# A change to a kernel

A Trainium2 kernel in Tile. Each change is traced through the code before it is run; then its result is given, and at the end why.

## The inputs

From the reference program:

~~~python
D_MODEL = 2048
BATCH = 1
SEQ = 256
DEPTH = 1
LRU_WIDTH = D_MODEL
LRU_HEADS = 16
LRU_HEAD_DIM = LRU_WIDTH // LRU_HEADS
CONV_W = 4
LRU_C = 8.0
HEAD_DIM = 128
N_Q_HEADS = 16
N_KV_HEADS = 4
GQA_GROUP = N_Q_HEADS // N_KV_HEADS
WINDOW = 128
ATTN_WIDTH = N_Q_HEADS * HEAD_DIM
KV_WIDTH = N_KV_HEADS * HEAD_DIM
N_BRANCHES = 2
C_IN = 2 * LRU_WIDTH + ATTN_WIDTH + 2 * KV_WIDTH + N_BRANCHES * D_MODEL
SPLITS = tuple(np.cumsum([LRU_WIDTH, LRU_WIDTH, ATTN_WIDTH, KV_WIDTH, KV_WIDTH]).tolist())
FFN_HIDDEN = int(math.ceil(8 * D_MODEL / 3 / 256) * 256)
N_MOD = 6
EPS = 1e-6
kernel_name = "hybrid_rglru_swa_sink_adaln_block"
_drawn_inputs = setup_inputs
def setup_inputs(seed: int = 0) -> dict:
    key = jax.random.key(seed)
    ks = jax.random.split(key, 24)
    f32 = jnp.float32
    def nrm(k, shape, scale):
        return jax.random.normal(k, shape, f32) * scale
    a0 = jax.random.uniform(ks[11], (DEPTH, LRU_WIDTH), f32, 0.9, 0.999)
    p0 = a0 ** (1.0 / LRU_C)
    lru_lambda = jnp.log(p0) - jnp.log1p(-p0)
    return {
        "x": nrm(ks[0], (BATCH, SEQ, D_MODEL), 1.0),
        "c": nrm(ks[1], (BATCH, D_MODEL), 1.0),
        "ada_w": nrm(ks[2], (DEPTH, D_MODEL, N_MOD * D_MODEL), D_MODEL ** -0.5),
        "ada_b": nrm(ks[3], (DEPTH, N_MOD * D_MODEL), 0.01),
        "norm1_g": 1.0 + nrm(ks[4], (DEPTH, D_MODEL), 0.02),
        "w_in": nrm(ks[5], (DEPTH, D_MODEL, C_IN), D_MODEL ** -0.5),
        "b_in": nrm(ks[6], (DEPTH, C_IN), 0.01),
        "conv_w": nrm(ks[7], (DEPTH, CONV_W, LRU_WIDTH), CONV_W ** -0.5),
        "conv_b": nrm(ks[8], (DEPTH, LRU_WIDTH), 0.01),
        "lru_wa": nrm(ks[9], (DEPTH, LRU_HEADS, LRU_HEAD_DIM, LRU_HEAD_DIM), LRU_HEAD_DIM ** -0.5),
        "lru_ba": nrm(ks[10], (DEPTH, LRU_WIDTH), 0.01),
        "lru_wx": nrm(ks[12], (DEPTH, LRU_HEADS, LRU_HEAD_DIM, LRU_HEAD_DIM), LRU_HEAD_DIM ** -0.5),
        "lru_bx": nrm(ks[13], (DEPTH, LRU_WIDTH), 0.01),
        "lru_lambda": lru_lambda,
        "sinks": nrm(ks[14], (DEPTH, N_Q_HEADS), 0.5),
        "w_lru_out": nrm(ks[15], (DEPTH, LRU_WIDTH, D_MODEL), LRU_WIDTH ** -0.5),
        "w_attn_out": nrm(ks[16], (DEPTH, ATTN_WIDTH, D_MODEL), ATTN_WIDTH ** -0.5),
        "w_o": nrm(ks[17], (DEPTH, D_MODEL, D_MODEL), D_MODEL ** -0.5),
        "norm2_g": 1.0 + nrm(ks[18], (DEPTH, D_MODEL), 0.02),
        "w_ffn_in": nrm(ks[19], (DEPTH, D_MODEL, 2 * FFN_HIDDEN), D_MODEL ** -0.5),
        "w_ffn_out": nrm(ks[20], (DEPTH, FFN_HIDDEN, D_MODEL), FFN_HIDDEN ** -0.5),
        "final_g": 1.0 + nrm(ks[21], (D_MODEL,), 0.02),
    }
def setup_inputs(seed=0):
    import zlib
    import numpy as np
    out = dict(_drawn_inputs(seed))
    spreads = {}
    factors = {'ada_b': 2.782,
     'norm1_g': 4.259,
     'b_in': 4.816,
     'conv_b': 5.821,
     'lru_ba': 40.35,
     'lru_bx': 27.97,
     'sinks': 7.97,
     'norm2_g': 4.583,
     'final_g': 7.701}
    for name, (base, spread) in spreads.items():
        noise = np.random.default_rng([zlib.crc32(name.encode()), seed]).standard_normal(out[name].shape)
        drawn = base * np.exp(spread * noise) if base else spread * noise
        out[name] = __import__('jax').numpy.asarray(drawn.astype(out[name].dtype))
    for name, factor in factors.items():
        out[name] = (out[name] * factor).astype(out[name].dtype)
    return out
~~~

## The kernel

This version passes the check below. Parts that the changes do not touch are left out, as marked.

~~~python
import math
from contextlib import ExitStack
import concourse.bass as bass
import concourse.tile as tile
from concourse import mybir
from concourse.masks import make_identity
from concourse._compat import with_exitstack
F32 = mybir.dt.float32
F32R = mybir.dt.float32r
AF = mybir.ActivationFunctionType
ALU = mybir.AluOpType
AX = mybir.AxisListType
PSUM = bass.MemoryType.PSUM
P = 128
D = 2048
S = 256
NK = D // P
HID = 5632
NH = HID // P
EPS = 1e-6
NEG = -1.0e30
QK = 128 ** -0.5
CH = 1024
V_C, V_N1, V_N2 = 0, 16, 32
V_BIN = 48
V_CW = V_BIN + 88
V_CB = V_CW + 64
V_BA, V_BX, V_LAM = V_CB + 16, V_CB + 32, V_CB + 48
V_ADA = V_CB + 64
V_SINK = V_ADA + 96
NV = V_SINK + 16
SL_U, SL_LG, SL_Q, SL_K, SL_V, SL_GL, SL_GA = 0, 4, 8, 12, 13, 14, 18
ADA_T = (0, 1, 2, 3, 4)
AHEAD, N_HI, N_LO, N_ADA, N_B4 = 6, 4, 3, 2, 25
N_H = 8
N_K = 1
N_WARM = (6, 15, 5)
N_WARM_2 = (2, 5)
N_PIECES, N_F, K_FIRST = 3, 4, 2
H_0 = 2.0
H_US = 0.07
AHEAD_T = 2.5
SLACK = (2.0, 2.0)
LATE = 1.0
T_START = (31.0, 33.0)
N_MADE, N_HOLD = 5, 4
N_SUM = (11, 8)
SEVEN = (6, 10, 12, 14, 18, 22, 24, 26, 30, 34)
SEVEN_1, SLAB_7, LAST_7 = (4, 6, 10, 12), 1, 2
TURNS = "--77-77-77-77-77--"
EARLY = NH - 2 * N_HOLD
ALL_M = 7
N_SPARE = 5
T_PE, T_DVE, T_ACT, T_DMA = 2.62 / 1024, 1.13 / 1024, 0.95 / 1024, 1.46 / 1024
@with_exitstack
def hybrid_layer(
    ctx: ExitStack, tc, vecs, x_t, x_r, ada_k, ada_t, ada_g, w_in, bv_row, bm_row, lru_w, w_lru, w_att, w_o,
    w_f1, w_f2a, w_f2d, w_f2b, w_f2c, fg_row, out,
):
    nc = tc.nc
    ctx.enter_context(tc.manual_schedule())
    const = ctx.enter_context(tc.tile_pool(name="const", bufs=1))
    wp = ctx.enter_context(tc.tile_pool(name="wp", bufs=1))
    bp = ctx.enter_context(tc.tile_pool(name="bp", bufs=N_B4 + N_H))
    ap_ = ctx.enter_context(tc.tile_pool(name="ap", bufs=1))
    sp = ctx.enter_context(tc.tile_pool(name="sp", bufs=2))
    ps = ctx.enter_context(tc.tile_pool(name="ps", bufs=8, space=PSUM))
    dp = ctx.enter_context(tc.tile_pool(name="dp", bufs=1, space=bass.MemoryType.DRAM))
    used = {"b4": 0, "m": 0}
    room = {"b4": N_B4 - 1, "m": 4}
    def free(b4=0, m=0):
        used["b4"] -= b4
        used["m"] -= m
    def b4(name, dt=F32, shape=(4, S)):
        used["b4"] += 1
        return bp.tile([P, *shape], dt, tag="b4", name=name)
    def h_tiles(name):
        ts = [bp.tile([P, 2, 2, S], F32R, tag="b4", name=f"{name}{i}") for i in range(N_H)]
        return [[ts[kt // 2][:, kt % 2, i, :] for i in range(2)] for kt in range(NK)]
    def sum_bank(name):
        return ps.tile([P, 512], F32, tag="bank", name=name)
    def wtile(name):
        return ps.tile([P, 2, S], F32, tag="bank", name=name)
    def mtile(name):
        used["m"] += 1
        return sum_bank(name)
    def f32(ap):
        return ap.bitcast(F32)
    def rows(t):
        return slice(t * P, (t + 1) * P)
    def early_root():
        nc.scalar.activation(sp.tile([P, 1], F32, tag="st", name="early"), eps_t, AF.Sqrt)
    vec = const.tile([P, NV], F32, name="vec")
    nc.sync.dma_start(vec, vecs)
    def load_x(name):
        ts = []
        for q in range(4):
            t = b4(f"{name}{q}")
            nc.sync.dma_start(t, x_t[:, 4 * q:4 * q + 4, :])
            ts.append(t)
        return ts
    xT = load_x("xT")
    first = [b4(f"ak{i}", F32, (NK // 2, P)) for i in range(2)]
    for i in range(2):
        nc.sync.dma_start(first[i], ada_k[i])
    ones = const.tile([P, P], F32, name="ones")
    nc.vector.memset(ones, 1.0)
    eps_t = const.tile([P, 1], F32, name="eps_t")
    nc.vector.memset(eps_t, EPS)
    ident = const.tile([P, P], F32, name="ident")
    make_identity(nc, ident)
    def keep_warm(n, of_w=False):
        warm = in_rows_of(wtile("warm")) if of_w else mtile("warm")
        for _ in range(n):
            nc.tensor.matmul(warm[:, 0:P], lhsT=ones, rhs=ones, start=True, stop=True)
        free(m=0 if of_w else 1)
    keep_warm(N_WARM[0])
    cact = const.tile([P, NK], F32, name="cact")
    nc.scalar.activation(cact, vec[:, V_C:V_C + NK], AF.Silu)
    early_root()
    crow = ap_.tile([P, D], F32, tag="pal", name="crow")
    c_ps = []
    for i in range(4):
        cs = slice(i * 512, (i + 1) * 512)
# ... lines 125 to 131 left out
    def squares(q):
        for h in ((slice(0, 4),) if q < 3 else (slice(0, 2), slice(2, 4))):
            nc.scalar.activation(sqx[q][:, h, :], xT[q][:, h, :], AF.Square)
        a = sqx[q]
        for n in (2, 1):
            nc.vector.tensor_tensor(a[:, 0:n, :], a[:, 0:n, :], a[:, n:2 * n, :], op=ALU.add)
        if q in (1, 2):
            nc.vector.tensor_tensor(a[:, 0, :], a[:, 0, :], sqx[q - 1][:, 0, :], op=ALU.add)
    def c_rows(a, b):
        for i in range(a, b):
            nc.vector.tensor_copy(crow[:, i * 512:(i + 1) * 512], c_ps[i])
            free(m=1)
# ... lines 144 to 152 left out
    def sum_first(a, b):
        for k in range(a, b):
            nc.tensor.matmul(
                sc_ps, lhsT=cact[:, k:k + 1].broadcast_to([P, P]), rhs=first[k // 8][:, k % 8, :],
                start=k == 0, stop=k == NK - 1,
            )
    clock = {"pe": 0.0, "dve": 0.0, "act": 0.0, "dma": 0.0, "slack": SLACK[0]}
    def charge(dve=0.0, act=0.0):
        clock["dve"] = max(clock["dve"], clock["pe"]) + dve
        clock["act"] = max(clock["act"], clock["pe"]) + act
    def load_time(cols):
        clock["dma"] = max(clock["dma"], clock["pe"]) + cols * T_DMA
        return clock["dma"] + 2
    posts = []
    streams = []
    sides = []
    def run_posts():
        for g in list(posts):
            try:
                charge(*next(g))
            except StopIteration:
                posts.remove(g)
    class Side:
        def __init__(self, gen, most=1):
            self.gen, self.most = gen, most
            self.cost = next(gen)
        def fits(self):
            c = self.cost
            return all(n == 0 or used[k] + n <= room[k] for k, n in zip(("b4", "m"), c[2:4])) and (len(c) < 5 or c[4]())
        def advance(self, force=False):
            if self.cost is None or not (force or self.fits()):
                return False
            charge(*self.cost[:2])
            self.cost = next(self.gen, None)
            return True
        def finish_to(self, there):
            while not there():
                assert self.advance(True)
        def finish(self, meanwhile):
            while self.cost is not None:
                if not self.advance():
                    clock["pe"] += 1
                    meanwhile()
    def run_sides(end):
        for s in sides:
            for _ in range(s.most):
                if s.cost is None:
                    break
                if max(clock["dve"], clock["pe"]) + s.cost[0] > end + clock["slack"]:
                    if s.fits():
                        return
                    break
                if max(clock["act"], clock["pe"]) + s.cost[1] > end + clock["slack"] or not s.advance():
                    break
    class Item:
        def __init__(self, src, cols, mm, post=None, keep=False, weight=1, used=None, before=()):
            self.src, self.cols, self.mm, self.post, self.keep, self.weight = src, cols, mm, post, keep, weight
            self.used, self.before = slice(*(used or (0, cols))), list(before)
            self.sums = None
    items = []
    live = {}
    at = {"fill": 0, "add": 0, "load": 0, "made": 0, "hi": 0, "lo": 0}
    def do_sum(j):
        def do(i):
            if items[i].sums is not None:
                items[i].sums[j]()
                load_time(CH)
        return do
    def do_load(i):
        src, cols = items[i].src, items[i].cols
        if callable(src):
            live[i] = [None, None, None, 0.0]
            return
        raw = wp.tile([P, CH], F32, tag="raw", name=f"raw{i}", bufs=AHEAD - 1)
        cs = items[i].used
        nc.sync.dma_start(raw[:, cs], src)
        live[i] = [raw, None, None, load_time(cs.stop - cs.start)]
    def do_made(i):
        src = items[i].src
        if callable(src):
            clock["dve"] = max(clock["dve"], live[i - 1][3])
            live[i][0], t = src(i)
            charge(t, 0)
            live[i][3] = clock["dve"]
    def do_hi(i):
        cs, keep = items[i].used, items[i].keep
        if keep:
            hi = b4(f"hi{i}", F32R, (CH,))
        else:
            hi = wp.tile([P, CH], F32R, tag="hi", name=f"hi{i}", bufs=N_HI)
        nc.scalar.copy(hi[:, cs], live[i][0][:, cs])
        clock["act"] = max(clock["act"], live[i][3])
        charge(0, (cs.stop - cs.start) * T_ACT)
        live[i][1], live[i][3] = hi, clock["act"]
    def do_lo(i):
        cs, keep = items[i].used, items[i].keep
        if keep:
            lo = b4(f"lo{i}", F32R, (CH,))
        else:
            lo = wp.tile([P, CH], F32R, tag="lo", name=f"lo{i}", bufs=N_LO)
        raw, hi = live[i][0], live[i][1]
        nc.vector.tensor_tensor(lo[:, cs], raw[:, cs], f32(hi[:, cs]), op=ALU.subtract)
        clock["dve"] = max(clock["dve"], live[i][3])
        charge((cs.stop - cs.start) * T_DVE, 0)
        live[i][2], live[i][3] = lo, clock["dve"]
    def upto(what, fn, n):
        while at[what] < min(n, len(items)):
            fn(at[what])
            at[what] += 1
    def step(i):
# ... lines 263 to 273 left out
        for stage in it.before:
            charge(*stage())
        for h in streams:
            h.fetch()
        _, hi, lo, t = live.pop(i)
        clock["pe"] = max(clock["pe"], t)
        end = clock["pe"] + it.cols * T_PE * it.weight
        it.mm(hi, lo)
        run_sides(end)
        clock["pe"] = end
        if it.post is not None:
            posts.append(it.post())
    def in_rows_of(bank):
        return bank.rearrange("p j n -> p (j n)")
    def mm3(ps, l, r, start, stop):
        (lh, ll), (rh, rl) = l, r
        nc.tensor.matmul(ps, lhsT=lh, rhs=rh, start=start, stop=False, skip_group_check=True)
        nc.tensor.matmul(ps, lhsT=lh, rhs=rl, start=False, stop=False, skip_group_check=True)
        nc.tensor.matmul(ps, lhsT=ll, rhs=rh, start=False, stop=stop, skip_group_check=True)
    def add_slab(slab, name, act, k0, k1, post, in_rows=False, before=None, late=0):
        banks = []
        def products(a, b):
            def go(hi, lo):
                if a == k0 + late and before is not None:
                    before()
                if a == k0:
                    banks.extend(wtile(f"{name}_{k0}_{i}") for i in range(2))
                parts = [(kt, f) for kt in range(a, b) for f in range(2 if in_rows else 4)]
                if b == k1:
                    parts.sort(key=lambda p: p[1])
                for kt, f in parts:
                    first, last = kt == k0, kt == k1 - 1
                    ah, al = act(kt)
                    c0 = (kt - a) * 512
                    if in_rows:
                        w = (hi[:, c0:c0 + 512], lo[:, c0:c0 + 512])
                        mm3(banks[f].rearrange("p j n -> p (j n)"), (ah[:, rows(f)], al[:, rows(f)]), w, first, last)
                    else:
                        cs = slice(c0 + f * P, c0 + (f + 1) * P)
                        mm3(banks[f // 2][:, f % 2, :], (hi[:, cs], lo[:, cs]), (ah, al), first and f % 2 == 0, last)
            return go
        for a in range(k0, k1, 2):
            b = min(a + 2, k1)
            items.append(Item(
                slab[:, a * 512:b * 512], (b - a) * 512, products(a, b), (lambda: post(banks)) if b == k1 else None,
            ))
    SUMS = 4
    def seven(loads, block, by_k, act, bank, begin, end, post=None):
        got = {}
        where = {(k, n): (k, n * 512) if by_k else (n, k * 512) for k in range(2) for n in range(2)}
        def products(*jobs):
            def go(hi, lo):
                for a, c0, to in jobs:
                    shared = to in "pqru"
                    w = [h[:, c0:c0 + 512] for h in (hi, lo)]
                    mm3(bank(to), act(a), w, begin and shared, end and shared)
            return go
        def fill():
            x = got["x"] = wp.tile([P, CH], F32, tag="araw", name="wx", bufs=N_ADA)
            for j in range(2):
                nc.gpsimd.dma_start(x[:, j * 512:(j + 1) * 512], block(0, 1))
        def add():
            for j in range(2):
                nc.gpsimd.dma_start(got["x"][:, j * 512:(j + 1) * 512], block(j, j), accum_op=ALU.add)
        def first(i):
            return got["x"], 0
        def second(i):
            def raw(*kn):
                l, c0 = where[kn]
                return live[i - 3 + l][0][:, c0:c0 + 512]
            y = b4("wy", F32, (CH,))
            free(b4=1)
            nc.vector.tensor_tensor(y[:, 0:512], got["x"][:, 0:512], raw(1, 1), op=ALU.add)
            nc.vector.tensor_tensor(y[:, 512:], y[:, 0:512], raw(1, 0), op=ALU.add)
            return y, 1.3
        plain = ((0, (0, 0), "p"), (1, (1, 0), "00"), (6, (1, 1), "01"))
        for l in range(2):
            jobs = [(a, where[kn][1], to) for a, kn, to in plain if where[kn][0] == l]
            cs = [where[kn][1] for _, kn, _ in plain if where[kn][0] == l]
            used = (min(cs), max(cs) + 512)
            items.append(Item(
                loads[l][:, slice(*used)], CH, products(*jobs), weight=0.25 * len(jobs), used=used,
            ))
        items.append(Item(first, CH, products((3, 0, "r"), (5, 512, "u")), weight=0.5))
        items[-1].sums = fill, add
        items.append(Item(second, CH, products((4, 0, "q"), (2, 512, "10")), post, weight=0.5))
    def sums_of(to, a11, a12, a21, a22):
        s1, s2, s3, s4 = (to[:, i, :] for i in range(SUMS))
        nc.vector.tensor_tensor(s1, a21, a22, op=ALU.subtract)
        nc.vector.tensor_tensor(s3, a11, a21, op=ALU.subtract)
        nc.vector.tensor_tensor(s2, s1, a11, op=ALU.subtract)
        nc.vector.tensor_tensor(s4, a12, s2, op=ALU.add)
    modc = const.tile([P, 6, NK], F32, name="modc")
    class Halves:
        def __init__(self, srcs):
            self.srcs, self.got, self.n, self.own = srcs, [], 0, 0
            self.spare, self.limit, self.ahead = lambda: False, len(srcs), AHEAD_T
        def fetch(self):
            while self.n < min(len(self.srcs), self.limit) and clock["dma"] < clock["pe"] + self.ahead:
                if self.own < N_ADA:
                    t = wp.tile([P, CH], F32, tag="araw", name=f"aw{self.n}", bufs=N_ADA)
                    self.own += 1
                    kind = "own"
                elif self.spare():
                    t = b4(f"aw{self.n}", F32, (CH,))
                    kind = "b4"
                else:
                    return
                nc.sync.dma_start(t, self.srcs[self.n])
                self.n += 1
                self.got.append((t, kind, load_time(CH)))
        def here(self):
            return bool(self.got) and self.got[0][2] < clock["pe"] + LATE
        def take(self):
            t, kind, _ = self.got.pop(0)
            if kind == "own":
                self.own -= 1
            else:
                free(b4=1)
            return t
    cols_done = set()
    def ada_cols(todo, halves):
        yield 0, 0
        for group in todo:
            for j in range(2):
                for m, kt in group:
                    v = V_ADA + m * NK + kt
                    dst = modc[:, m, kt:kt + 1]
                    if not halves.got:
                        halves.fetch()
                    yield CH * T_DVE + 0.1, 0, 0, 0, halves.here
                    r = halves.take()
# ... lines 406 to 408 left out
                    )
                    halves.fetch()
            for m, kt in group:
                if m in (1, 4):
# ... lines 413 to 416 left out
    def hact(kt):
        while kt not in h_done:
            if not hmod.advance() and not ada.advance():
                clock["pe"] += 1
                halves.fetch()
        return h[kt]
    normed = set()
    h_done = set()
    def x_norm(kt, n):
        x = xT[kt // 4][:, kt % 4:kt % 4 + n, :]
        nc.vector.tensor_tensor(x, x, rx.unsqueeze(1).broadcast_to([P, n, S]), op=ALU.mult)
        normed.update(range(kt, kt + n))
    hx = {}
    def h_f32(kt):
        tj = hx[kt] = sp.tile([P, S], F32, tag="t2", name=f"hx{kt}")
        nc.scalar.activation(
            tj, xT[kt // 4][:, kt % 4, :], AF.Identity, bias=modc[:, 0, kt:kt + 1], scale=modc[:, 1, kt:kt + 1],
        )
    def h_low(kt):
        nc.vector.tensor_tensor(h[kt][1], hx[kt], f32(h[kt][0]), op=ALU.subtract)
        h_done.add(kt)
# ... lines 438 to 458 left out
        free(b4=4)
        make_mask()
    START = [s + g for g in range(4) for s in (SL_U, SL_LG)] + [SL_K, SL_V] + list(range(SL_Q, SL_Q + 4))
# ... lines 462 to 489 left out
    def piece_ready(i):
        def before():
            if i == N_PIECES - 1:
                sides[:0] = mix
                halves.spare = lambda: False
                clock["slack"] = SLACK[1]
        return before
    bvb = []
    def load_bias():
        bvb.append(b4("bvb", F32, (512,)))
        nc.sync.dma_start(bvb[0], bv_row.partition_broadcast(P))
    class First:
        def __init__(self, slabs):
            self.slabs, self.w, self.banks = slabs, {}, []
        def load(self, kt):
            for n, s in enumerate(self.slabs):
                if n % 2 == 0:
                    t = b4(f"wf{kt}{n}", F32, (2, 512))
                self.w[kt, n] = t[:, n % 2, :]
                nc.sync.dma_start(t[:, n % 2, :], w_in[s][:, kt * 512:(kt + 1) * 512])
# ... lines 510 to 522 left out
        def post(self, n):
            for _ in start_post(0, self.slabs[n])(self.banks[n]):
                pass
            if n > 1:
                free(m=2)
# ... lines 528 to 550 left out
    def ada_rows():
        got = Halves([ada_g[kt, :, j * CH:(j + 1) * CH] for kt in range(NK) for j in range(2)])
        got.spare = lambda: len(got.got) - got.own < N_SPARE
# ... lines 554 to 556 left out
        pa = ap_.tile([P, D], F32, tag="pal", name="pa")
# ... lines 558 to 579 left out
    nsp = const.tile([P, NK], F32, name="nsp")
    psp = const.tile([P, NK], F32, name="psp")
    def decay(_):
        lam = vec[:, V_LAM:V_LAM + NK]
        e_ = sp.tile([P, NK], F32, tag="sm", name="e_")
        z_ = sp.tile([P, NK], F32, tag="sm2", name="z_")
        w_ = sp.tile([P, NK], F32, tag="sm3", name="w_")
# ... lines 587 to 629 left out
        waiting = []
        def sigmoids():
            for ps, dst, i, vb in waiting:
                for j in range(2):
                    h = 4 * g + 2 * i + j
                    nc.scalar.activation(dst[:, 2 * i + j, :], ps[:, j, :], AF.Sigmoid, bias=vec[:, vb + h:vb + h + 1])
            waiting.clear()
            free(m=2)
# ... lines 638 to 649 left out
        free(b4=1)
# ... lines 651 to 674 left out
        free(b4=5)
# ... lines 676 to 681 left out
        free(b4=1)
        y_hi[g], y_lo[g] = yh, yl
    masks = []
    def make_mask():
        mask = sp.tile([P, 256], F32, tag="rx", name="mask", bufs=1)
        masks.append(mask)
        nc.vector.memset(mask, 0.0)
        nc.gpsimd.affine_select(
            out=mask[:, 0:P], in_=mask[:, 0:P], compare_op=ALU.is_gt, fill=NEG, base=0,
            pattern=[[1, P]], channel_multiplier=-1,
        )
        nc.gpsimd.affine_select(
            out=mask[:, P:256], in_=mask[:, P:256], compare_op=ALU.is_ge, fill=NEG, base=0,
            pattern=[[-1, P]], channel_multiplier=1,
        )
    at_hi, at_lo = {}, {}
    def attention(g):
# ... lines 699 to 703 left out
        for blk in range(2):
# ... lines 705 to 727 left out
            mx = sp.tile([P, 4], F32, tag="mx", name=f"mx{g}{blk}")
            nm = sp.tile([P, 4], F32, tag="nm", name=f"nm{g}{blk}")
            den = sp.tile([P, 4], F32, tag="den", name=f"den{g}{blk}")
            es = sp.tile([P, 4], F32, tag="es", name=f"es{g}{blk}")
# ... lines 732 to 753 left out
            for kb in range(blk + 1):
                pT = sp.tile([P, 512], F32, tag="t2", name=f"pT{g}{blk}{kb}")
# ... lines 756 to 769 left out
        free(b4=2)
        at_hi[g], at_lo[g] = oh, ol
    def mixers(todo):
        for f, g in todo:
            yield from f(g)
    gl, m_hi, m_lo = {}, {}, {}
    bias = {}
    def load_gate_bias(s):
        def before():
            bias[s] = sp.tile([P, 512], F32, tag="bm", name=f"bm{s}", bufs=1)
            nc.sync.dma_start(bias[s], bm_row[(s - SL_GL) * 512:(s - SL_GL + 1) * 512].partition_broadcast(P))
        return before
    def gate_post(s, i, to):
        def post(banks):
            dst, b = b4(f"gate{s}", F32, (2, 512)), bias.pop(s)
            for t in range(2):
                nc.vector.tensor_tensor(dst[:, t, :], in_rows_of(banks[t]), b, op=ALU.add)
            yield 1.4, 0
            nc.scalar.activation(dst, dst, AF.Sigmoid)
            to[i] = dst
            yield 0, 1.1
        return post
    def gated(banks, g):
        for t in range(2):
            nc.vector.tensor_tensor(g[:, t, :], in_rows_of(banks[t]), g[:, t, :], op=ALU.mult)
    def lru_post(s):
        def post(banks):
            if s == 3:
                free(b4=8)
                halves.spare = lambda: len(halves.got) - halves.own < N_SPARE and (
                    len(at_lo) == 4 or used["b4"] + 4 <= room["b4"]
                )
            gated(banks, gl[s])
            yield 1.4, 0
        return post
    def turned(rows_, name):
        pts = [mtile(f"{name}{i}").rearrange("p (j n) -> p j n", n=S) for i in range(2)]
        for j in range(4):
            for t in range(2):
                nc.tensor.transpose(pts[j // 2][:, j % 2, rows(t)], rows_[:, t, j * P:(j + 1) * P], ident)
        return pts
    def parts_of(pts, hi, lo):
        for i in range(2):
            nc.scalar.copy(hi[:, 2 * i:2 * i + 2, :], pts[i])
        yield 0, 1.2
        for i in range(2):
            nc.vector.tensor_tensor(lo[:, 2 * i:2 * i + 2, :], pts[i], f32(hi[:, 2 * i:2 * i + 2, :]), op=ALU.subtract)
        free(m=2)
        yield 1.4, 0
    def att_post(s):
        def post(banks):
            gated(banks, ga[s])
            yield 1.4, 0
            nc.vector.tensor_tensor(ga[s], ga[s], gl[s], op=ALU.add)
            yield 1.13, 0
            yield 0, 0
            pts = turned(ga[s], f"mt{s}")
            yield 0, 0
            mh, ml = b4(f"mh{s}", F32R), b4(f"ml{s}", F32R)
            yield from parts_of(pts, mh, ml)
            m_hi[s], m_lo[s] = mh, ml
            free(b4=2)
        return post
    def force(g):
        return any([m.advance() for m in mix])
    def of(his, los, until=None):
        def act(kt):
            g = kt // 4
            while until is not None and g not in los:
                assert until(g), (used, [x.cost for x in mix])
            while until is None and g not in los:
                run_posts()
            return his[kt // 4][:, kt % 4, :], los[kt // 4][:, kt % 4, :]
        return act
# ... lines 844 to 852 left out
    g1d = dp.tile([NK, P], F32, name="g1d")
    def gate_rows():
        while not {(2, kt) for kt in range(NK)} <= cols_done:
            ada.advance(True)
        ps = mtile("g1_ps")
        nc.tensor.transpose(ps[0:NK, 0:P], modc[:, 2, :], ident)
        row = sp.tile([P, S], F32, tag="t2", name="g1_row")
        nc.scalar.copy(row[0:NK, 0:P], ps[0:NK, 0:P])
        free(m=1)
# ... lines 862 to 869 left out
    x1d = dp.tile([S, D], F32, name="x1d")
    xr, x1T, pts = [], {}, {}
    ss2 = const.tile([P, 2, 4], F32, name="ss2")
    def load_rows(s):
        def before():
            xr.append(b4(f"xr{s}", F32, (2, 512)))
            nc.sync.dma_start(xr[s], x_r[:, s * 512:(s + 1) * 512].rearrange("(t p) n -> p t n", p=P))
            if s == 3:
                ada.finish(halves.fetch)
        return before
    def keep_rows(s):
        nc.sync.dma_start(x1d[:, s * 512:(s + 1) * 512].rearrange("(t p) n -> p t n", p=P), xr[s])
    def g1_of(s):
        return g1[s // 2][:, s % 2 * 512:(s % 2 + 1) * 512]
# ... lines 884 to 905 left out
    def hold_sides():
        clock["slack"] = -1e9
        return 0, 0
    items[-2].before.append(hold_sides)
    def turn(p, of_w=False):
        pt = wtile(f"pt{p}") if of_w else mtile(f"pt{p}").rearrange("p (j n) -> p j n", n=S)
        for j in range(2):
            for t in range(2):
                c = (2 * p + j) % 4 * P
                nc.tensor.transpose(pt[:, j, rows(t)], xr[p // 2][:, t, c:c + P], ident)
        pts[p] = (pt, 0 if of_w else 1)
    def turned_copy(p, eng):
        pt, m = pts.pop(p)
        x1T[p] = b4(f"x1T{p}", F32, (2, S))
        eng(x1T[p], pt)
        free(m=m)
    h2, h_sum = {}, {}
    def second_norm(banks):
# ... lines 924 to 937 left out
        sr = sp.tile([P, 2], F32, tag="rc", name="sr")
# ... lines 939 to 951 left out
        def scaled(p, r):
            if p in pts:
                (pt, m), x1T[p] = pts.pop(p), b4(f"x1T{p}", F32, (2, S))
            else:
                pt, m = x1T[p], 0
            for j in range(2):
                nc.vector.scalar_tensor_tensor(
                    x1T[p][:, j, :], pt[:, j, :], modc[:, 4, 2 * p + j:2 * p + j + 1], r, op0=ALU.mult, op1=ALU.mult
                )
            free(m=m)
        def high(p):
            for j in range(2):
                kt = 2 * p + j
                nc.scalar.activation(hh[kt][0], x1T[p][:, j, :], AF.Identity, bias=modc[:, 3, kt:kt + 1])
        def low(p):
            for j in range(2):
                kt = 2 * p + j
                nc.vector.scalar_tensor_tensor(
                    hh[kt][1], x1T[p][:, j, :], modc[:, 3, kt:kt + 1], f32(hh[kt][0]),
                    op0=ALU.add, op1=ALU.subtract,
                )
        def rest():
# ... lines 974 to 981 left out
            for k in SEVEN_1:
# ... lines 983 to 986 left out
                hs = sp.tile([P, 512], F32, tag="t2", name=f"hs{k}").rearrange("p (i n) -> p i n", n=P)
# ... lines 988 to 1006 left out
    def h2act(kt):
        return h2["parts"][kt]
    def gate_f_post(s):
        def post(banks):
            sg = silu[s] = b4(f"sg{s}", F32, (2, 512))
            for t in range(2):
                nc.scalar.activation(sg[:, t, :], in_rows_of(banks[t]), AF.Silu)
            yield 0, 1.3
        return post
    def up_f_post(s):
        def post(banks):
            sg = silu.pop(s)
            for t in range(2):
                nc.vector.tensor_tensor(sg[:, t, :], in_rows_of(banks[t]), sg[:, t, :], op=ALU.mult)
            yield 1.4, 0
            yield 0, 0
            pts = turned(sg, f"ft{s}_")
            yield 0, 0
            yield from f_parts(s, pts)
        return post
    def f_parts(s, pts):
        seven_ = [j for j in range(2) if 4 * s + 2 * j in SEVEN]
        if not seven_:
            fh, fl = b4(f"fh{s}", F32R), b4(f"fl{s}", F32R)
            yield from parts_of(pts, fh, fl)
            f_hi[s], f_lo[s] = fh, fl
            return
        plain_ = [j for j in range(2) if j not in seven_]
        if plain_:
            fc = b4(f"fc{s}", F32R, (2, 2, S))
            nc.scalar.copy(fc[:, 0], pts[plain_[0]])
        for j in seven_:
            fs = f_sum[4 * s + 2 * j] = b4(f"fs{s}{j}", F32, (8, P))
            nc.scalar.copy(fs[:, 0:2, :], pts[j][:, :, 0:P])
            nc.scalar.copy(fs[:, 2, :], pts[j][:, 1, P:])
        yield 0, 1.3
        if plain_:
            nc.vector.tensor_tensor(fc[:, 1], pts[plain_[0]], f32(fc[:, 0]), op=ALU.subtract)
            f_hi[s], f_lo[s] = fc[:, 0], fc[:, 1]
        for j in seven_:
            fs = f_sum[4 * s + 2 * j]
            sums_of(fs[:, 3:7, :], fs[:, 0, :], fs[:, 1, :], pts[j][:, 0, P:], fs[:, 2, :])
        free(m=2)
        yield 1.5, 0
    def add_pair(s):
        banks, v = {}, {}
        def bank(to):
            if to not in banks:
                banks[to] = sum_bank(f"f{to}_{s}")
            return banks[to]
        def plain(k, n):
            def go(hi, lo):
                for t in range(2):
                    for kt in (k, k + 1):
                        c0 = (kt - k) * 512
                        a = [h[:, rows(t)] for h in h2act(kt)]
                        mm3(bank(f"{t}{n}"), a, (hi[:, c0:c0 + 512], lo[:, c0:c0 + 512]), kt == 0, kt == NK - 1)
            return go
        def act(k):
            def of_a(a):
                if a > 2:
                    return [h_sum[k][:, h, a - 3, :] for h in range(2)]
                return [h[:, rows(a // 2)] for h in h2act(k + (a > 0))]
            return of_a
        def shared():
            for i in range(2):
                v[i] = b4(f"v{i}_{s}", F32, (2, 512))
            g, x = v[0], v[1]
            nc.scalar.copy(g[:, 0, :], banks["p"])
            yield 0, 0.6
            nc.vector.tensor_tensor(x[:, 0, :], banks["q"], g[:, 0, :], op=ALU.add)
            nc.vector.tensor_tensor(g[:, 1, :], banks["u"], x[:, 0, :], op=ALU.add)
            yield 1.3, 0
            nc.vector.tensor_tensor(x[:, 1, :], banks["r"], g[:, 1, :], op=ALU.subtract)
            nc.vector.tensor_tensor(x[:, 0, :], banks["r"], x[:, 0, :], op=ALU.subtract)
            yield 1.3, 0
        def gated_rows():
            g, x = v[0], v[1]
            for t in range(2):
# ... lines 1086 to 1089 left out
            nc.vector.tensor_tensor(x, x, g, op=ALU.mult)
            free(b4=1)
            yield 4.0, 1.4
            yield 0, 0
            pts = turned(x, f"ft{s}_")
            free(b4=1)
            yield 0, 0
            yield from f_parts(s, pts)
        start = len(items)
        sevens = SEVEN_1 if s < 10 else SEVEN_1[:LAST_7]
        others = [k for k in range(0, NK, 2) if k not in sevens]
        for k in others[:2] + list(sevens[:2]) + others[2:3] + list(sevens[2:]) + others[3:]:
            loads = [w_f1[s + 11 * n][:, k * 512:(k + 2) * 512] for n in range(2)]
            if k in sevens:
                last = k == sevens[-1]
                seven(
                    loads, lambda j, n, k=k: w_f1[s + 11 * n][:, (k + j) * 512:(k + j + 1) * 512], False, act(k), bank,
                    k == sevens[0], last, shared if last else None,
                )
                continue
            for n in range(2):
                items.append(Item(loads[n], CH, plain(k, n), gated_rows if (k, n) == (others[-1], 1) else None))
        if s == SLAB_7:
            items[start - ALL_M].before.append(all_modulations)
    def all_modulations():
        ada_ffn.finish(streams[-1].fetch)
        return 0, 0
    for s in range(11):
        if s >= SLAB_7:
            add_pair(s)
            continue
        add_slab(w_f1[s], f"fg{s}", h2act, 0, NK, gate_f_post(s), True)
        add_slab(w_f1[11 + s], f"fu{s}", h2act, 0, NK, up_f_post(s), True)
    fact = of(f_hi, f_lo)
    fin = {}
    def last_first():
        ada_ffn.finish(streams[-1].fetch)
        for h in range(2):
            fin["fg", h] = bp.tile([P, CH], F32, tag="b4", name=f"fg{h}")
            for t in range(2):
                fin["x2", t, h] = bp.tile([P, CH], F32, tag="b4", name=f"x2{t}{h}")
        fin["ss"] = const.tile([P, 2, 5], F32, name="ss3")
    def x2_of(t, a, b):
        return fin["x2", t, a // CH][:, a % CH:(b - 1) % CH + 1]
    def fg_of(a, b):
        return fin["fg", a // CH][:, a % CH:(b - 1) % CH + 1]
    def bank(t, n):
        if (t, n) not in fin:
            fin[t, n] = sum_bank(f"pf{t}{n}")
        return fin[t, n]
    def fetch_last():
        yield 0, 0
        for h in range(2):
            cs = slice(h * CH, (h + 1) * CH)
            for t in range(2):
                nc.sync.dma_start(fin["x2", t, h], x1d[rows(t), cs])
            yield 0, 0
            nc.sync.dma_start(fin["fg", h], fg_row[cs].partition_broadcast(P))
            yield 0, 0
    def out_products(jobs, t2=(0, 1), hold=None, after=None):
        def go(hi, lo):
            if hold is not None:
                hold.extend((hi, lo, j) for j in jobs)
            if jobs[0][:2] == (0, 0):
                last_first()
                sides.append(Side(fetch_last()))
            for t in t2:
                for kt in sorted({j[0] for j in jobs}):
                    ah, al = fact(kt)
                    mine = [j for j in jobs if j[0] == kt]
                    for k, (l, w) in enumerate(((ah, hi), (ah, lo), (al, hi))):
                        for _, n, c0 in mine:
                            nc.tensor.matmul(
                                bank(t, n), lhsT=l[:, rows(t)], rhs=w[:, c0:c0 + 512], start=kt == 0 and k == 0,
                                stop=kt == (EARLY - 2 if (t, n) == (1, 3) else NH) - 1 and k == 2, skip_group_check=True,
                            )
            if after is not None:
                after()
        return go
    def seven_last(k, n, src):
        parts = {}
        def parts_high():
            hi = parts[0] = b4(f"ah{n}_{k}", F32R, (8, P))
            nc.scalar.copy(hi[:, 0:7, :], f_sum[k][:, 0:7, :])
            return 0, 0.9
        def parts_low():
            lo = parts[1] = b4(f"al{n}_{k}", F32R, (8, P))
            nc.vector.tensor_tensor(lo[:, 0:7, :], f_sum[k][:, 0:7, :], f32(parts[0][:, 0:7, :]), op=ALU.subtract)
            return 1.0, 0
        def own(to):
            if to not in "pqru":
                return bank(int(to[0]), n + int(to[1]))
            if k == SEVEN[0]:
                fin[to] = sum_bank(f"p{to}{n}")
            return fin[to]
        items[-3].before.append(parts_high)
        items[-2].before.append(parts_low)
        seven(
            (src[k], src[k + 1]), lambda j, i: src[k + j][:, i * 512:(i + 1) * 512], True,
            lambda a: [parts[h][:, a, :] for h in range(2)], own, k == SEVEN[0], k == SEVEN[-1],
            (lambda: combined(n)) if k == SEVEN[-1] else None,
        )
    def combined(n):
        v = [b4(f"v{n}{i}", F32, (2, 512)) for i in range(2)]
        pq, pqu, pqr, pqur = v[0][:, 0, :], v[0][:, 1, :], v[1][:, 0, :], v[1][:, 1, :]
        nc.scalar.copy(pq, fin["p"])
        def add(t, j, x):
            y = sp.tile([P, 512], F32, tag="t2", name=f"yv{n}{t}{j}")
            x2 = x2_of(t, (n + j) * 512, (n + j + 1) * 512)
            nc.vector.tensor_tensor(y, x, bcs[5][:, (n + j) * 512:(n + j + 1) * 512], op=ALU.mult)
            nc.vector.tensor_tensor(x2, y, x2, op=ALU.add)
        yield 0, 0.6
        add(0, 0, pq)
        nc.vector.tensor_tensor(pq, fin["q"], pq, op=ALU.add)
        yield 1.8, 0
        nc.vector.tensor_tensor(pqu, fin["u"], pq, op=ALU.add)
        nc.vector.tensor_tensor(pqr, fin["r"], pq, op=ALU.subtract)
        nc.vector.tensor_tensor(pqur, fin["r"], pqu, op=ALU.subtract)
        yield 1.8, 0
        add(0, 1, pqr)
# ... lines 1210 to 1213 left out
        free(b4=2)
# ... lines 1215 to 1217 left out
    def add_block(t, ps, c0, cols, dst=None):
        x2 = x2_of(t, c0, c0 + cols)
        y = sp.tile([P, 512], F32, tag="t2", name=f"y{t}_{c0}")[:, :cols]
        nc.vector.tensor_tensor(y, ps, bcs[5][:, c0:c0 + cols], op=ALU.mult)
        dst = x2 if dst is None else dst
        nc.vector.tensor_tensor(dst, y, x2, op=ALU.add)
        return y, dst
    def residual(t, n):
        y, x2 = add_block(t, fin[t, n], n * 512, 512)
        yield
        nc.scalar.activation(y, x2, AF.Square, accum_out=fin["ss"][:, t, n:n + 1])
    def blocks(n0, n1):
        def post():
            last = None
            for n in range(n0, n1):
                for t in range(2):
                    g = residual(t, n)
                    next(g)
                    if last is not None:
                        next(last, None)
                    last = g
                    yield 1.2, 0.7
            next(last, None)
            for t in range(2):
                for _ in range(6 * (n1 - n0 - 1)):
                    yield 0, 0
                x2 = x2_of(t, n0 * 512, n1 * 512)
                nc.vector.tensor_tensor(x2, x2, fg_of(n0 * 512, n1 * 512), op=ALU.mult)
                yield 0.6 * (n1 - n0), 0.7 * (1 - t)
        return post
    for n, src in ((0, w_f2a), (2, w_f2d)):
        kinds = {"7": iter(SEVEN), "-": iter(k for k in range(0, EARLY, 2) if k not in SEVEN)}
        turns = [next(kinds[c]) for c in TURNS]
        for k in turns + list(range(EARLY, NH if n == 0 else EARLY, 2)):
            if k in SEVEN:
                seven_last(k, n, src)
                continue
            for kt in (k, k + 1):
                items.append(Item(
                    src[kt], CH, out_products([(kt, n, 0), (kt, n + 1, 512)]), blocks(0, 2) if kt == NH - 1 else None,
                ))
    for i, k in enumerate(range(EARLY, NH, 2)):
        items.append(Item(
            w_f2b[i], CH, out_products([(k, 2, 0), (k + 1, 2, 512)]), blocks(2, 3) if k == NH - 2 else None,
        ))
    held = []
    def root(t, ss, bias):
        r = sp.tile([P, 1], F32, tag="r3", name=f"r3{t}")
        nc.scalar.activation(r, ss, AF.Sqrt, bias=bias, scale=1.0 / D)
        return r
    def finish_first():
        for _ in residual(0, 3):
            pass
        st = sp.tile([P, 1], F32, tag="st", name="st30")
        nc.vector.tensor_reduce(st, fin["ss"][:, 0, 0:4], axis=AX.X, op=ALU.add)
        r = root(0, st, eps_t)
        nc.vector.reciprocal(r, r)
        o, late = out[rows(0), :], x2_of(0, 1536, D)
        nc.scalar.activation(fin["x2", 0, 0], fin["x2", 0, 0], AF.Copy, scale=r)
        nc.sync.dma_start(o[:, :CH], fin["x2", 0, 0])
        nc.vector.scalar_tensor_tensor(late, late, r, fg_of(1536, D), op0=ALU.mult, op1=ALU.mult)
        nc.vector.tensor_scalar(x2_of(0, CH, 1536), x2_of(0, CH, 1536), r, None, op0=ALU.mult)
        nc.sync.dma_start(o[:, CH:], fin["x2", 0, 1])
    def early_rows():
        add_block(1, fin[1, 3], 3 * 512, 512)
        early_root()
        yield 1.2, 0
    def last_rows():
        for i in range(2):
            ps = fin["late", i] = wtile(f"late{i}")[:, 0, :]
            for n, (hi, lo, (kt, _, c0)) in enumerate(held):
                mm3(
                    ps, [a[:, rows(1)] for a in fact(kt)], [w[:, c0 + i * 256:c0 + (i + 1) * 256] for w in (hi, lo)],
                    n == 0, n == len(held) - 1,
                )
    def finish_last():
        ss = fin["ss"][:, 1, :]
        a, b = 1536, 1792
        y, _ = add_block(1, fin["late", 0], a, 256)
        nc.scalar.activation(y, x2_of(1, a, b), AF.Square, accum_out=ss[:, 3:4])
        z = b4("z")[:, 0, :]
        y, _ = add_block(1, fin["late", 1], b, 256, z)
        nc.scalar.activation(y, z, AF.Square, accum_out=ss[:, 4:5])
        pre = sp.tile([P, 1], F32, tag="st", name="st31")
# ... lines 1302 to 1307 left out
        for i in (0, 2, 3, 1):
            cs = slice(i * 512, (i + 1) * 512)
            x2 = x2_of(1, cs.start, cs.stop)
            if i == 0:
                nc.scalar.activation(x2, x2, AF.Copy, scale=r)
            else:
                nc.vector.tensor_scalar(x2, x2, r, None, op0=ALU.mult)
            if i == 3:
                nc.sync.dma_start(out[rows(1), CH:], fin["x2", 1, 1])
            elif i < 2:
                nc.scalar.dma_start(out[rows(1), cs], x2)
# ... lines 1319 to 1333 left out
    def fetch_to(n):
        halves.spare, halves.limit, halves.ahead = lambda: halves.n < n, n, 1e9
        halves.fetch()
# ... lines 1337 to 1348 left out
    rc = sp.tile([P, 2], F32, tag="rc", name="rc")
    nc.scalar.activation(rc, ssc[:, 0:2], AF.Sqrt, bias=eps_t, scale=1.0 / D)
    free(m=1)
    sum_first(NK // 2, NK)
    def until(cols):
        while not cols <= cols_done:
            ada.advance(True)
# ... lines 1356 to 1364 left out
    rx = sp.tile([P, S], F32, tag="rx", name="rx", bufs=1)
# ... lines 1366 to 1376 left out
    hx[0] = sp.tile([P, S], F32, tag="t2", name="hx0")
    nc.vector.tensor_scalar(hx[0], x0, modc[:, 0, 0:1], None, op0=ALU.add)
    normed.update((0, 1))
    free(b4=6, m=1)
    for n in range(N_F):
        begin.products(0, n)
    for _ in range(3):
# ... lines 1384 to 1421 left out
    def slabs(w):
        n = w.shape[1] // 512
        return w.reshape(NK, P, n, 512).transpose(2, 1, 0, 3).reshape(n, P, NK * 512)
    def pairs(w):
        return w.reshape(-1, 2, P, 512).transpose(0, 2, 1, 3).reshape(-1, P, CH)
# ... lines 1427 to 1449 left out
def kernel(**inputs):
# ... lines 1451 to 1454 left out
    for name, a in _layout(inputs).items():
        arrays[f"in_{name}_dram"] = a
        args.append(
            nc.dram_tensor(f"in_{name}_dram", a.shape, mybir.dt.from_np(a.dtype), kind="ExternalInput").ap()
        )
    args.append(nc.dram_tensor("out_dram", (S, D), F32, kind="ExternalOutput").ap())
# ... lines 1461 to 1465 left out
~~~

## The check

Each version is built for the chip and then run in the instruction-level simulator with its race detector on. The run must end, and the outputs must be finite and agree with the reference within bounds. A version can fail by a data race, a semaphore race, a deadlock, NaN or inf, wrong values, a read of memory that it has not written, or a refusal by the build. The simulator fills memory that was never written with NaN and refuses most reads of bytes that still belong to an earlier tile. Tile gives a tile its slot at its first write; tiles of one tag take their slots in the order in which the code first writes them, while other ready work may be reordered; a deadlock over slots is found when the kernel is built. The race detector takes semaphore waits and drains, with what follows from them, as order. Queue order serves between TensorE's matmuls and transposes, except in the row-tile case below; on another engine it does not order a compute instruction's write after an earlier compute instruction's read, whatever the distance. It also counts as data races, when nothing orders them, two engines on one PSUM bank and 32-partition quadrant, reads included; two matmuls from different row tiles of one tiling mode into one bank and quadrant; and two Pool instructions in which different Q7 cores both read or both write the same 16 partitions, the cores being counted from each operand's start partition. A wait on an engine's compute instruction covers its earlier compute instructions. Most reads of SBUF or PSUM bytes last written under another tensor's name are refused, padding included.

## Change 1, to the kernel above

~~~diff
--- before.py
+++ after.py
@@ -44,12 +44,11 @@
 LATE = 1.0
 T_START = (31.0, 33.0)
 N_MADE, N_HOLD = 5, 4
-N_SUM = (11, 8)
-SEVEN = (6, 10, 12, 14, 18, 22, 24, 26, 30, 34)
-SEVEN_1, SLAB_7, LAST_7 = (4, 6, 10, 12), 1, 2
-TURNS = "--77-77-77-77-77--"
+N_SUM = (16, 11)
+SEVEN = tuple(range(6, 36, 4))
+SEVEN_1, SLAB_7 = (4, 8, 12), 1
+TURNS = "--7-7-7-7-7-7-7-7-"
 EARLY = NH - 2 * N_HOLD
-ALL_M = 7
 N_SPARE = 5
 T_PE, T_DVE, T_ACT, T_DMA = 2.62 / 1024, 1.13 / 1024, 0.95 / 1024, 1.46 / 1024
 @with_exitstack
@@ -61,7 +60,7 @@
     ctx.enter_context(tc.manual_schedule())
     const = ctx.enter_context(tc.tile_pool(name="const", bufs=1))
     wp = ctx.enter_context(tc.tile_pool(name="wp", bufs=1))
-    bp = ctx.enter_context(tc.tile_pool(name="bp", bufs=N_B4 + N_H))
+    bp = ctx.enter_context(tc.tile_pool(name="bp", bufs=N_B4 + N_H + N_ADA))
     ap_ = ctx.enter_context(tc.tile_pool(name="ap", bufs=1))
     sp = ctx.enter_context(tc.tile_pool(name="sp", bufs=2))
     ps = ctx.enter_context(tc.tile_pool(name="ps", bufs=8, space=PSUM))
@@ -329,7 +328,7 @@
                     mm3(bank(to), act(a), w, begin and shared, end and shared)
             return go
         def fill():
-            x = got["x"] = wp.tile([P, CH], F32, tag="araw", name="wx", bufs=N_ADA)
+            x = got["x"] = bp.tile([P, CH], F32, tag="b4", name="wx")
             for j in range(2):
                 nc.gpsimd.dma_start(x[:, j * 512:(j + 1) * 512], block(0, 1))
         def add():
@@ -341,8 +340,7 @@
             def raw(*kn):
                 l, c0 = where[kn]
                 return live[i - 3 + l][0][:, c0:c0 + 512]
-            y = b4("wy", F32, (CH,))
-            free(b4=1)
+            y = bp.tile([P, CH], F32, tag="b4", name="wy")
             nc.vector.tensor_tensor(y[:, 0:512], got["x"][:, 0:512], raw(1, 1), op=ALU.add)
             nc.vector.tensor_tensor(y[:, 512:], y[:, 0:512], raw(1, 0), op=ALU.add)
             return y, 1.3
@@ -371,7 +369,7 @@
         def fetch(self):
             while self.n < min(len(self.srcs), self.limit) and clock["dma"] < clock["pe"] + self.ahead:
                 if self.own < N_ADA:
-                    t = wp.tile([P, CH], F32, tag="araw", name=f"aw{self.n}", bufs=N_ADA)
+                    t = bp.tile([P, CH], F32, tag="b4", name=f"aw{self.n}")
                     self.own += 1
                     kind = "own"
                 elif self.spare():
@@ -1096,21 +1094,19 @@
             yield 0, 0
             yield from f_parts(s, pts)
         start = len(items)
-        sevens = SEVEN_1 if s < 10 else SEVEN_1[:LAST_7]
-        others = [k for k in range(0, NK, 2) if k not in sevens]
-        for k in others[:2] + list(sevens[:2]) + others[2:3] + list(sevens[2:]) + others[3:]:
+        for k in range(0, NK, 2):
             loads = [w_f1[s + 11 * n][:, k * 512:(k + 2) * 512] for n in range(2)]
-            if k in sevens:
-                last = k == sevens[-1]
+            if k in SEVEN_1:
+                last = k == SEVEN_1[-1]
                 seven(
                     loads, lambda j, n, k=k: w_f1[s + 11 * n][:, (k + j) * 512:(k + j + 1) * 512], False, act(k), bank,
-                    k == sevens[0], last, shared if last else None,
+                    k == SEVEN_1[0], last, shared if last else None,
                 )
                 continue
             for n in range(2):
-                items.append(Item(loads[n], CH, plain(k, n), gated_rows if (k, n) == (others[-1], 1) else None))
+                items.append(Item(loads[n], CH, plain(k, n), gated_rows if (k, n) == (NK - 2, 1) else None))
         if s == SLAB_7:
-            items[start - ALL_M].before.append(all_modulations)
+            items[start].before.append(all_modulations)
     def all_modulations():
         ada_ffn.finish(streams[-1].fetch)
         return 0, 0
@@ -1124,10 +1120,6 @@
     fin = {}
     def last_first():
         ada_ffn.finish(streams[-1].fetch)
-        for h in range(2):
-            fin["fg", h] = bp.tile([P, CH], F32, tag="b4", name=f"fg{h}")
-            for t in range(2):
-                fin["x2", t, h] = bp.tile([P, CH], F32, tag="b4", name=f"x2{t}{h}")
         fin["ss"] = const.tile([P, 2, 5], F32, name="ss3")
     def x2_of(t, a, b):
         return fin["x2", t, a // CH][:, a % CH:(b - 1) % CH + 1]
@@ -1137,22 +1129,24 @@
         if (t, n) not in fin:
             fin[t, n] = sum_bank(f"pf{t}{n}")
         return fin[t, n]
-    def fetch_last():
-        yield 0, 0
-        for h in range(2):
+    def fetch(h, *what):
+        def stage():
             cs = slice(h * CH, (h + 1) * CH)
-            for t in range(2):
-                nc.sync.dma_start(fin["x2", t, h], x1d[rows(t), cs])
-            yield 0, 0
-            nc.sync.dma_start(fin["fg", h], fg_row[cs].partition_broadcast(P))
-            yield 0, 0
+            for t in what:
+                if t == "fg":
+                    x = fin["fg", h] = bp.tile([P, CH], F32, tag="b4", name=f"fg{h}")
+                    nc.sync.dma_start(x, fg_row[cs].partition_broadcast(P))
+                else:
+                    x = fin["x2", t, h] = bp.tile([P, CH], F32, tag="b4", name=f"x2{t}{h}")
+                    nc.sync.dma_start(x, x1d[rows(t), cs])
+            return 0, 0
+        return stage
     def out_products(jobs, t2=(0, 1), hold=None, after=None):
         def go(hi, lo):
             if hold is not None:
                 hold.extend((hi, lo, j) for j in jobs)
             if jobs[0][:2] == (0, 0):
                 last_first()
-                sides.append(Side(fetch_last()))
             for t in t2:
                 for kt in sorted({j[0] for j in jobs}):
                     ah, al = fact(kt)
@@ -1239,13 +1233,14 @@
                     yield 1.2, 0.7
             next(last, None)
             for t in range(2):
-                for _ in range(6 * (n1 - n0 - 1)):
+                for _ in range((18, 6)[t] * (n1 - n0 - 1)):
                     yield 0, 0
                 x2 = x2_of(t, n0 * 512, n1 * 512)
                 nc.vector.tensor_tensor(x2, x2, fg_of(n0 * 512, n1 * 512), op=ALU.mult)
                 yield 0.6 * (n1 - n0), 0.7 * (1 - t)
         return post
     for n, src in ((0, w_f2a), (2, w_f2d)):
+        start = len(items)
         kinds = {"7": iter(SEVEN), "-": iter(k for k in range(0, EARLY, 2) if k not in SEVEN)}
         turns = [next(kinds[c]) for c in TURNS]
         for k in turns + list(range(EARLY, NH if n == 0 else EARLY, 2)):
@@ -1256,6 +1251,13 @@
                 items.append(Item(
                     src[kt], CH, out_products([(kt, n, 0), (kt, n + 1, 512)]), blocks(0, 2) if kt == NH - 1 else None,
                 ))
+        end = len(items)
+        if n == 0:
+            items[end - 12].before.append(fetch(0, 0, 1))
+        else:
+            items[start + 8].before.append(fetch(0, "fg"))
+            items[end - 14].before.append(fetch(1, 0, 1))
+            items[end - 6].before.append(fetch(1, "fg"))
     for i, k in enumerate(range(EARLY, NH, 2)):
         items.append(Item(
             w_f2b[i], CH, out_products([(k, 2, 0), (k + 1, 2, 512)]), blocks(2, 3) if k == NH - 2 else None,
~~~

### Trace

1. Hunks, in order.
 - Constants: `N_SUM` (11, 8) to (16, 11); `SEVEN` ten to eight pairs; `SEVEN_1` to (4, 8, 12); new `TURNS`; `LAST_7` and `ALL_M` go.
 - Pool `bp`: tag b4 has 25+8+2 = 35 slots, formerly 33.
 - `fill`, `second` and `Halves.fetch`: "wx", "wy" and "aw" become uncounted b4 tiles; tag "araw" leaves `wp`.
 - `add_pair`: k runs 0, 2, ..., 14, and slab 10 keeps three sevens; `all_modulations` moves to `items[start]`.
 - `fin` x2 and fg are allocated where they are fetched, in `before` stages instead of a Side; `blocks` delays 18 and 6 turns.

2. SBUF bytes. A b4 slot is 4*256*4 = 4096 bytes. Two are added and the two 4096-byte araw slots go, so the sum is unchanged. All three moved tiles are [P, 1024] F32 and fit the slot.

3. Do the constants agree? `EARLY` = 44-8 = 36, which is 18 pairs. `SEVEN` = 6, 10, 14, 18, 22, 26, 30, 34, which is 8. `TURNS` has 10 dashes and 8 sevens, 18 in all. The dashes are k = 0, 2, 4, 8, 12, 16, 20, 24, 28, 32. The first seven is 6 (`k == SEVEN[0]`) and the last is 34. Bank (1,3) stops at kt = EARLY-3 = 33, the last plain product of the final dash (k = 32). Neither iterator runs short.

4. f tiles. Slabs 1..8 contain one seven (4s+2): fc plus fs. Slabs 0, 9, 10 use fh, fl. Each is two slots, 22 in total. The old slabs 3 and 6, with both halves in `SEVEN`, also took two, so the stock of f tiles is equal.

5. Can the b4 slots run out, now that wx is filled 16 ahead? Take `first` at item i. If the fill runs at step i-15 and lo at i-2 (`N_LO`), x lives 13 steps. `step` is partly left out, so these offsets come from the constants. Sevens are 6 items apart within a slab, so three x can overlap briefly around i-3, when wy is made too. That is four uncounted tiles.

6. Follow the tightest slab boundary, with t = 0 the first item of slab 10. Slab 10's firsts are t = 6, 12, 18, with fills at -9, -3, 3.
 - At t = -1: f 18, h 8, h_sum 3 (one each, if `rest` uses b4), wx 2, v 2, total 33.
 - At t = 3: f 19, h 7 (the tile of k = 0 is done), h_sum 3, wx 3, wy 1, total 33.
 - At t = 5: f 20, h 6, h_sum 3, wx 2, wy 1, total 32.
 - Later each k retires an h tile.
 Old slab 9 by the same count: f 18 + h 8 + h_sum 4 + wy 1 = 31 of 33. The margin is two slots in both, so an unseen resident tile that fitted before still fits.

7. Slab 9, middle: t = 15 gives f 18, h 8, h_sum 3, wx 2, wy 1 = 32; t = 20 gives 18+8+3+2+2 = 33. It does not exceed 35.

8. ada_ffn now overlaps the first fills: slab 1's fills come at start-9 and start-3, while `all_modulations` runs at start. With araw shared, that overlap could have blocked. Here own 2 and wx 2 draw on 35 slots when f holds at most two, h 8, h_sum 3, silu about 2 and spares about 5. The total is about 24.

9. FFN2 slots. Parts: `items[-3].before` falls on the preceding seven's last item, so ah of the next seven overlaps ah and al, giving 3. Then 22 + 3 + wx 3 + wy 1 = 29. x2 of half 0 makes 31 and fg makes 32. Combined's two v come 10 items before the end of pass 0, when no further seven's parts are open and wx is low. Pass 2 retires fs and f tiles before half 1's three tiles are wanted at end-14 and end-6.

10. Are x2 and fg allocated before each reader? Pass 0 has 60 items; its last seven is end-14..end-11 and `combined(0)` is posted after end-11. `fetch(0, 0, 1)` runs before end-12, hence earlier. Pass 2 has 52 items; its last seven ends at end-3, and `fetch(1, 0, 1)` is at end-14. fg half 0 is fetched at start+8; its reader in `blocks(0, 2)` comes after 4+18 = 22 post turns. One turn per step, or even two, leaves it later than 8. fg half 1 at end-6 precedes `blocks(2, 3)` after the w_f2b items. DMA completion is covered by tracked tile dependencies. The x1d reads come after `keep_rows` writes to the same DRAM tile.

11. PSUM at the slab 10 to FFN2 turn, where `LAST_7` used to free p, q, r, u early. Let the last seven item be m. `shared` stages fall at m+1 (p), m+2 (q, u) and m+3 (r). FFN2's first item, m+3, needs four banks in one go. Does r's read precede it? The visible end of `step` calls `it.mm` with no `run_posts` between `before` and it, so posts must run in the left-out head, ahead of mm. Stage 3 is then emitted first: four banks are free, four hold slab 10's sums, eight in all. `gated_rows` starts at m+3 and frees those; `turned` at m+5 takes two and `free(m=2)` comes at m+7, before r and u at m+9. This closes on the assumption of one post turn per step.

12. PSUM in slabs 1..9: k = 4 remains the first seven and k = 12 the last, so the bank timeline is the old one. Pass 0 to pass 2 also keeps the opening "--7".

13. Accumulating DMA: `fill` writes x, `add` follows 5 items later with `accum_op` on gpsimd. The Trainium skill's DMA page asks for a wait on the earlier DMA's completion before an accumulate over the same bytes; both touch the same tile, so the tracked dependency supplies it. Issue from GpSimd is the legal side for accumulate.

14. Algebra: the block lists passed to `seven` are unchanged, and `kt == 0` / `kt == NK - 1` in `plain` still land on plain ks 0 and 14. h_sum keys come from `for k in SEVEN_1` in `rest`, whose body is partly left out.

15. Weighing: no fault is certain. The riskiest new access is the first FFN2 product's four banks right after slab 10's shared sums, closed by posts running ahead of `it.mm(hi, lo)`; next is the b4 total, closed by `bufs=N_B4 + N_H + N_ADA`. The forecast is a pass, with a slot deadlock the main residual risk.

Verdict before the run: it passes the check (chance of passing: 77 in 100).

### Result

The version passed the check. It also gave the right result on a Trainium2 chip.

## Why change 1 passed

A near version deadlocked:

~~~text
DeadlockException: Deadlock detected!
Tile pb3_8728 (needed by I-8729, InstMatmult from kernel.py::573) is waiting for a slot of tag 'bank' of pool 'ps' (bufs=8); all of that tag's slots are held by f00_1_8572, f01_1_8594, f10_1_8579, f11_1_8601, fp_1_8684, fq_1_8721, fr_1_8708, fu_1_8712.
Tile lo303_8756 (needed by I-8757, InstTensorTensor from kernel.py::253) is waiting for a slot of tag 'lo' of pool 'wp' (bufs=3); all of that tag's slots are held by lo300_8706, lo301_8719, lo302_8732.
[cut]
~~~

From that version to this one:

~~~diff
--- before.py
+++ after.py
@@ -1106,5 +1106,5 @@
             for n in range(2):
                 items.append(Item(loads[n], CH, plain(k, n), gated_rows if (k, n) == (NK - 2, 1) else None))
-        if s == SLAB_7 + 1:
+        if s == SLAB_7:
             items[start].before.append(all_modulations)
     def all_modulations():
~~~

The place that could most easily have broken is PSUM, where slab 1's pair meets the unfinished FFN modulations. `add_pair` takes its banks through `sum_bank`, which does not raise `used["m"]`. Once its first seven is in flight, four plain sums and p, q, r, u hold all of `bufs=8`. For slots, `Side.fits` tests only `used[k] + n <= room[k]` with `"m": 4`, so it would still admit a side that wants a bank.

The passing version prevents this with `if s == SLAB_7:` and `items[start].before.append(all_modulations)`. `step` runs `before` stages ahead of `it.mm(hi, lo)`, so `ada_ffn.finish` completes before slab 1 writes any bank.

The near version tested `s == SLAB_7 + 1`, so the finish came only at slab 2. Its message shows the result: `pb3_8728` waits for `bank` while `f00_1`, `f01_1`, `f10_1`, `f11_1`, `fp_1`, `fq_1`, `fr_1` and `fu_1` hold all eight. `pb3` is likely a row-modulation bank of `ada_rows`, whose lines are left out. Its matmul sits on TensorE ahead of the slab 1 products that would complete those sums, and `lo303` then likely waits behind the same stall.

The rule comes from the code and the message: a tag's slots must cover the uncounted holders too.

The trace in hindsight. The outcome was right, but the deciding place was not reached. Step 8 saw `all_modulations` at `start` and counted only b4 slots ("about 24"), never the PSUM banks that the side needs.
Step 12 is false: "so the bank timeline is the old one". The shared banks span items 4 to 19 of 22, formerly 4 to 21 of 24, and the finish moved from `items[start - ALL_M]`, seven items early, to `items[start]`.
The recounts of steps 3, 4, 9 and 10 hold.
Steps 5, 10 and 11 rest on left-out lines of `step`, and steps 6 and 14 on those of `rest`. The pass settles the doubts about slots and post order for the build only.

To carry over. When a change moves the point that forces a side generator to finish, count the PSUM banks live there, including those taken outside the kernel's own counter, and check that the side ends before the main stream holds all of them.
